# A change to a kernel

A Trainium2 kernel in raw Bass. Each change is traced through the code before it is run; then its result is given, and at the end why.

## The inputs

From the reference program:

~~~python
D_MODEL = 1024
BATCH = 1
SEQ = 512
DEPTH = 1
HEAD_DIM = 64
NORM_EPS = 1e-6
RWKV_HEADS = 8
RWKV_WIDTH = RWKV_HEADS * HEAD_DIM
LORA_DECAY = 64
LORA_AAA = 64
LORA_GATE = 128
RWKV_COLS = 3 * RWKV_WIDTH + LORA_DECAY + LORA_AAA + LORA_GATE
RWKV_SPLITS = (RWKV_WIDTH, 2 * RWKV_WIDTH, 3 * RWKV_WIDTH,
               3 * RWKV_WIDTH + LORA_DECAY, 3 * RWKV_WIDTH + LORA_DECAY + LORA_AAA)
RWKV_GN_EPS = 64e-5
CONV_WIDTH = 512
CONV_K = 3
CONV_COLS = 3 * CONV_WIDTH
ATTN_GROUPS = ((128, 1), (512, 4), (2048, 16))
HEADS_PER_GROUP = 4
ATTN_HEADS = HEADS_PER_GROUP * len(ATTN_GROUPS)
ATTN_WIDTH = ATTN_HEADS * HEAD_DIM
ATTN_COLS = 3 * ATTN_WIDTH
ATTN_OUT_WIDTH = HEADS_PER_GROUP * HEAD_DIM
ALIBI_MAX_EXP = 8.0
N_BRANCH = 3
GATE_COLS = N_BRANCH * D_MODEL
IN_COLS = RWKV_COLS + CONV_COLS + ATTN_COLS + GATE_COLS
IN_SPLITS = (RWKV_COLS, RWKV_COLS + CONV_COLS, RWKV_COLS + CONV_COLS + ATTN_COLS)
D_FF = ((8 * D_MODEL + 767) // 768) * 256
~~~

The reference program's inputs, by name, type and shape:

~~~text
x: float32 [1, 512, 1024]
norm_mix_pre: float32 [1, 1024]
norm_mix_post: float32 [1, 1024]
norm_ffn_pre: float32 [1, 1024]
norm_ffn_post: float32 [1, 1024]
w_in: float32 [1, 1024, 8704]
rwkv_mu: float32 [1, 1792]
rwkv_w0: float32 [1, 512]
rwkv_w_up: float32 [1, 64, 512]
rwkv_a0: float32 [1, 512]
rwkv_a_up: float32 [1, 64, 512]
rwkv_g_up: float32 [1, 128, 512]
rwkv_k_k: float32 [1, 512]
rwkv_k_a: float32 [1, 512]
rwkv_r_k: float32 [1, 8, 64]
rwkv_ln_w: float32 [1, 512]
rwkv_ln_b: float32 [1, 512]
conv_w: float32 [1, 3, 512]
w_branch: float32 [1, 1280, 1024]
w_out: float32 [1, 1024, 1024]
w_ffn_in: float32 [1, 1024, 5632]
w_ffn_out: float32 [1, 2816, 1024]
~~~

## The kernel

This version passes the check below. Parts that the changes do not touch are left out, as marked.

~~~python
import math
from contextlib import ExitStack
import concourse.bass as bass
from concourse import mybir
def hybrid_layer(nc, x, norm_mix_post, norm_ffn_pre, norm_ffn_post, w_in, rwkv_w_up, rwkv_a_up, rwkv_g_up,
                 rwkv_ln_w, rwkv_ln_b, w_branch, w_out, w_ffn_in, w_ffn_out, x_t, channel_params, out, spill):
    F = mybir.dt.float32
    R = mybir.dt.float32r
    I32 = mybir.dt.int32
    ALU = mybir.AluOpType
    ACT = mybir.ActivationFunctionType
    AX = mybir.AxisListType.X
    P = 128
    SEQ, D = x.shape[1], x.shape[2]
    NT = SEQ // P
    KT = D // P
    HD = 64
    RW = rwkv_ln_w.shape[1]
# ... lines 19 to 27 left out
    FT = w_ffn_out.shape[1] // P
    DFF = FT * P
    RT = 3 * NJ + 2
    GATE0 = w_in.shape[2] - 3 * D
    PROJ_T = GATE0 // P
    CONV_T = 0
    ATT_T = RT + 3 * CJ
    SPILL_CONV, SPILL_ATT, SPILL_GATE = 0, 3 * CJ, PROJ_T - RT
    BT = 2 * NJ + 2
    NORM_EPS, GN_EPS = 1e-6, 64e-5
# ... lines 38 to 42 left out
    SC = 256
    SLOT = KT * SC
    N_RWKV = RT * P // SC
# ... lines 46 to 50 left out
    N_MERGE, N_OUT, N_FIN, N_FOUT = D // SC, KT // 2, FT, FT // 2
# ... lines 52 to 54 left out
    S_FIN = S_OUT + N_OUT
    S_FOUT = S_FIN + N_FIN
    N_SLOTS = S_FOUT + N_FOUT
    C_MU = 0
    C_W0 = C_MU + RT
# ... lines 60 to 64 left out
    C_PRE = C_CONV + 3 * CJ
    C_FPRE = C_PRE + KT
    N_PARAMS = C_FPRE + KT
    N_UNSCALED = 5
    N_WARM = 10
# ... lines 70 to 76 stand in the diff
            return (4 * math.prod(shape[1:]) + 31) // 32 * 32
        def fixed(name, shape, dt=F):
            t = nc.alloc_sbuf_tensor_at(name, shape, dt, offset=top[0])
            top[0] += size(shape)
# ... lines 81 to 95 left out
        lora_up = fixed("lora_up", [P, RW])
        g_up = fixed("g_up", [P, RW])
        params = fixed("params", [P, 68])
        stat = fixed("stat", [P, 64])
# ... lines 100 to 108 left out
        AT_S = up32(RT * PITCH * 4)
        AT_C = up32((RT + CJ) * PITCH * 4)
        AT_Q = up32(ATT_T * PITCH * 4)
# ... lines 112 to 155 left out
        xm, o = arena("xm", [P, RT, P], AT_Q)
# ... lines 157 to 168 left out
        bkd, o = arena("bkd", [P, NJ, 2 * P], o)
# ... lines 170 to 192 left out
        f_hi, o = arena("f_hi", [P, FT, SEQ], 0, R)
        f_lo, o = arena("f_lo", [P, FT, SEQ], o, R)
        x1, o = arena("x1", [P, NT, D], o)
        gain_ffn, o = arena("gain_ffn", [P, D], o)
        f_sig, e = arena("f_sig", [P, SEQ], o)
        f_act, e = arena("f_act", [P, SEQ], e)
        squares, _ = arena("squares", [P, D], o)
        row, _ = arena("row", [P, D], e)
# ... lines 201 to 204 left out
        ps = ctx.enter_context(nc.psum_tensor("ps", [P, 8, SEQ], F))
# ... lines 206 to 210 left out
        def sem(name):
            return ctx.enter_context(nc.semaphore(name))
        raw_loaded = [sem("raw_loaded_even"), sem("raw_loaded_odd")]
        hi_ready, lo_ready, slot_used = sem("hi_ready"), sem("lo_ready"), sem("slot_used")
# ... lines 215 to 229 left out
        xin_loaded, gains_loaded, out_stored = sem("xin_loaded"), sem("gains_loaded"), sem("out_stored")
        gain_ffn_loaded = sem("gain_ffn_loaded")
        dve_chain, act_chain, pool_chain = sem("dve_chain"), sem("act_chain"), sem("pool_chain")
# ... lines 233 to 235 left out
        z_squared, x1_squared = sem("z_squared"), sem("x1_squared")
# ... lines 237 to 264 left out
        y_hi_ready, y_lo_ready = sem("y_hi_ready"), sem("y_lo_ready")
        att_tile_done = sem("att_tile_done")
        att_merged, pair_merged, merged_ready = sem("att_merged"), sem("pair_merged"), sem("merged_ready")
        branch_read = sem("branch_read")
        z_tile_done, z_root, x1_ready = sem("z_tile_done"), sem("z_root"), sem("x1_ready")
# ... lines 270 to 275 stand in the diff
            return proj[:, j0:j0 + n, lo:lo + width]
        def head_of(gi, hh, which):
            rows, j = slice(HD * (hh % 2), HD * (hh % 2) + HD), hh // 2
            return proj[rows, ATT_T + which * AJ + 2 * gi + j, PAD:PAD + SEQ]
        def sort_tokens(ap):
# ... lines 281 to 294 left out
        MT_PAIRS = [(0, 2), (1, 3), (4, 6), (5, 7)]
        mt_bank = lambda h: (1, 2, 3, 1)[[h in pair for pair in MT_PAIRS].index(True)]
# ... lines 297 to 300 left out
        own = [slice(HD * c, HD * c + HD) for c in range(2)]
        other = [own[1], own[0]]
# ... lines 303 to 333 left out
        row_diag = lora_up[:].rearrange("p (t c) -> p t c", t=NT)
        row_ones = chunk_run[:, 0:P]
        z_of = lambda t: ps[:, 2 * t:2 * t + 2].rearrange("p a b -> p (a b)")
# ... lines 337 to 343 left out
            def link(self, ins):
                self.k += 1
                ins.then_inc(self.sem, 1)
                self.eng.wait_ge(self.sem, self.turn * self.per + self.base + self.k)
# ... lines 348 to 355 left out
        def _(sp):
# ... lines 357 to 361 left out
            def load(n, parts):
                b = par(n)
                if not (isinstance(n, int) and n < 2):
                    sp.wait_ge(lo_ready, lo_of(n - 2))
                for dst, src in parts:
                    sp.dma_start(dst, src).then_inc(raw_loaded[b], 16)
# ... lines 368 to 371 left out
            sp.dma_start(params[:, 0:N_PARAMS], channel_params).then_inc(params_loaded, 16)
            xt = x_t.rearrange("(k p) t -> p k t", p=P)
            for i, (k0, k1) in enumerate(PIECES):
                sp.dma_start(x_ct[:, k0:k1], xt[:, k0:k1]).then_inc(piece_loaded[i], 16)
                sp.dma_start(half8(0)[:, k0:k1], wi[0][:, k0:k1]).then_inc(piece_loaded[i], 16)
                sp.dma_start(half8(1)[:, k0:k1], wi[1][:, k0:k1]).then_inc(second_loaded[i], 16)
            sp.dma_start(lora_up[0:HD, :], rwkv_w_up[0]).then_inc(ups_loaded, 16)
            sp.dma_start(lora_up[HD:P, :], rwkv_a_up[0]).then_inc(ups_loaded, 16)
            sp.dma_start(g_up[:], rwkv_g_up[0]).then_inc(ups_loaded, 16)
            sp.dma_start(ln_wb[:, 0], rwkv_ln_w.broadcast_to((P, RW))).then_inc(ln_loaded, 16)
            sp.dma_start(ln_wb[:, 1], rwkv_ln_b.broadcast_to((P, RW))).then_inc(ln_loaded, 16)
# ... lines 383 to 389 left out
            sp.wait_ge(xm_ready.sem, NT)
            for b in range(2):
                sp.wait_ge(spilled[b], 16 * (3 * CJ // 4))
            sp.dma_start(cols(CONV_T, 3 * CJ), sd[:, SPILL_CONV:SPILL_CONV + 3 * CJ]).then_inc(conv_loaded, 16)
# ... lines 394 to 396 left out
            sp.wait_ge(y_ready.sem, NT)
            for b in range(2):
                sp.wait_ge(spilled[b], 16 * ((3 * CJ + 3 * AJ + 3) // 4))
            for which in range(3):
                sp.dma_start(cols(ATT_T + which * AJ, 2), sd[:, SPILL_ATT + which * AJ:SPILL_ATT + which * AJ + 2]).then_inc(win_loaded, 16)
# ... lines 402 to 404 left out
            for which in range(3):
                sp.dma_start(cols(ATT_T + which * AJ + 2, AJ - 2),
# ... lines 407 to 410 left out
            def load_gates(g):
                for br in range(2):
                    sp.dma_start(g_ab[:, g % 2, br], gate[br][:, 2 * g:2 * g + 2]).then_inc(g_ab_loaded[g % 2], 16)
# ... lines 414 to 418 left out
            sp.wait_ge(pv_done, N_PAIRS)
            sp.wait_ge(spilled[1 - last], SPILLED[1 - last])
            sp.wait_ge(spilled[last], SPILLED[last] - 16)
            sp.dma_start(g_att[:, 0:KT // 2], gate[2][:, 0:KT // 2]).then_inc(g_att_loaded[0], 16)
            sp.wait_ge(spilled[last], SPILLED[last])
            sp.dma_start(g_att[:, KT // 2:KT], gate[2][:, KT // 2:KT]).then_inc(g_att_loaded[1], 16)
            load_merge(1)
            sp.wait_ge(y_lo_ready, BT)
            load_gates(0)
            load_gates(1)
            for g in range(2, N_MERGE):
                load_merge(g)
                sp.wait_ge(pair_merged, g - 1)
                load_gates(g)
            for m in range(N_OUT):
                par.b = (S_OUT + m) % 2
                load(S_OUT + m, [(half2(par.b), wo[m])])
                if m == 0:
                    sp.wait_ge(slot_used, S_ATT + 1)
                    sp.dma_start(x_in[:], x[0].rearrange("(t p) d -> p t d", p=P)).then_inc(xin_loaded, 16)
                    sp.dma_start(gain_mix[:], norm_mix_post.broadcast_to((P, D))).then_inc(gains_loaded, 16)
                if m == 1:
                    sp.wait_ge(slot_used, S_OUT)
                    sp.wait_ge(pair_merged, N_MERGE)
                    sp.dma_start(gain_pre[:], norm_ffn_pre.broadcast_to((P, D))).then_inc(gains_loaded, 16)
            sp.dma_start(gain_ffn[:], norm_ffn_post.broadcast_to((P, D))).then_inc(gain_ffn_loaded, 16)
            wf2 = w_ffn_in[0].rearrange("(k p) (half n two c) -> n two half p k c", p=P, c=P, half=2, two=2)
            with sp.Fori(0, N_FIN // 2, 1) as i:
                for b in range(2):
                    par.b = (S_FIN + b) % 2
                    dst = w_raw[:, par.b].rearrange("p (k half c) -> p k half c", k=KT, half=2)
                    load(i * 2 + (S_FIN + b), [(dst[:, :, 0], wf2[i, b, 0]), (dst[:, :, 1], wf2[i, b, 1])])
# ... lines 451 to 457 stand in the diff
            if i is None:
                return value
            return i * (stride // 2 * (32 if n >= S_FIN else 16)) + value
        @block.gpsimd
        def _(pool):
# ... lines 463 to 470 left out
            for i, (k0, k1) in enumerate(PIECES):
                c = slice(k0 * SC, k1 * SC)
# ... lines 473 to 547 left out
        def _(act):
# ... lines 549 to 551 left out
            def high(n, loaded, b):
                act.wait_ge(raw_loaded[b], loaded)
                if not (isinstance(n, int) and n < 2):
                    act.wait_ge(slot_used, n - 1)
                s.copy(w_hi[:, b], w_raw[:, b]).then_inc(hi_ready, 1)
            def root_mean_square(src, junk, c, root, squared, n, done):
                s.activation(junk, src, ACT.Square, accum_out=stat[:, c:c + 1]).then_inc(squared, 1)
                act.wait_ge(squared, n)
                s.activation(stat[:, root:root + 1], stat[:, c:c + 1], ACT.Sqrt, bias=stat[:, S_EPS:S_EPS + 1],
                             scale=1.0 / D).then_inc(done, 1)
            def z_root_of(t, turn, slots):
                if t < NT - 1:
                    act.wait_ge(z_tile_done, turn * (NT - 1) + t + 1)
                else:
                    act.wait_ge(slot_used, slots)
                root_mean_square(z_of(t), squares[:], S_Z + t, (S_SIGMA, S_Z)[turn] + t, z_squared, turn * NT + t + 1, z_root)
# ... lines 568 to 577 left out
            for i, (k0, k1) in enumerate(PIECES):
# ... lines 579 to 581 left out
                for k in range(k0, k1):
                    s.activation(b_hi[:, k], x_ct[:, k], ACT.Copy,
                                 scale=params[:, C_PRE + k:C_PRE + k + 1]).then_inc(b_hi_ready, 1)
                act.wait_ge(second_loaded[i], 16)
                s.copy(w_hi[:, 1, c], w_raw[:, 1, c]).then_inc(second_hi_ready if k1 < KT else hi_ready, 1)
            for k in range(KT):
                if k >= 3:
                    act.wait_ge(sq_added, k - 2)
                s.activation(sq_x[:, k % 2] if k else sq_sum[:], x_ct[:, k], ACT.Square).then_inc(sq_made, 1)
# ... lines 591 to 593 left out
            s.activation(rstd_x[:], ps[:, 6], ACT.Sqrt, bias=stat[:, S_EPS:S_EPS + 1], scale=1.0 / D).then_inc(root_x_ready, 1)
# ... lines 595 to 603 left out
            def rwkv(T):
# ... lines 605 to 609 left out
                def evacuate(q):
# ... lines 611 to 616 left out
                    else:
                        act.wait_ge(slot_used, T * PER_T + (N_RWKV + k + 1))
# ... lines 619 to 629 left out
                def lora_inputs(turn):
                    act.wait_ge(xm_ready.sem, xm_ready.at(turn))
                    s.activation(xm[0:HD, RT - 2], xm[0:HD, RT - 2], ACT.Tanh).then_inc(lora_ready.sem, 1)
                    s.activation(xm[:, RT - 1], xm[:, RT - 1], ACT.Sigmoid).then_inc(gate_ready.sem, 1)
# ... lines 634 to 636 left out
                s.activation(sq[:], kk[:], ACT.Square).then_inc(sq_ready.sem, 1)
# ... lines 638 to 646 left out
                s.activation(sq[:], sq[:], ACT.Sqrt).then_inc(norm_ready.sem, 1)
# ... lines 648 to 653 left out
                s.activation(cum[:], cum[:], ACT.Exp, scale=DECAY).then_inc(exps_ready.sem, 1)
# ... lines 655 to 691 left out
                s.activation(y2[:], y1[:], ACT.Square).then_inc(y_sq.sem, 1)
                need(y_var)
                s.activation(small[:, 48:48 + NH], small[:, 48:48 + NH], ACT.Sqrt).then_inc(y_std.sem, 1)
# ... lines 695 to 701 left out
                dst = y_a[:].rearrange("p j (t c) -> p j t c", c=P)[:, :, T]
# ... lines 703 to 714 left out
            def keep(i):
# ... lines 716 to 720 left out
                else:
                    act.wait_ge(slot_used, n + 1)
# ... lines 723 to 729 left out
            def exponents(u):
                kind, hh = u // HG, u % HG
                act.wait_ge(scores_max, u + 1)
                for t in range(NT):
                    c = slice(2 * P * t + (P if kind == 0 and t == 0 else 0), 2 * P * (t + 1))
                    last = s.activation(p_buf[:, u % 4, c], p_buf[:, u % 4, c], ACT.Exp, bias=less_top(u)[:, t:t + 1],
                                        accum_out=sum_of(kind, t)[:, hh:hh + 1])
# ... lines 737 to 802 left out
            z_root_of(0, 0, S_FIN)
            z_root_of(1, 0, S_FIN)
# ... lines 805 to 807 left out
            z_root_of(2, 0, S_FIN)
            z_root_of(3, 0, S_FIN)
# ... lines 810 to 814 left out
            def ffn_in(i):
                for b in range(2):
# ... lines 817 to 822 left out
                    dst = f_hi[:].rearrange("p (n two) t -> p n two t", two=2)
                    s.copy(dst[:, i, b], f_act[:]).then_inc(f_hi_ready, 1)
            with act.Fori(0, N_FIN // 2 - 1, 1) as i:
                ffn_in(i)
# ... lines 827 to 849 stand in the diff
            link(v.tensor_scalar(params[:, C_OMKA:C_OMKA + NJ], params[:, C_KA:C_KA + NJ], -1.0, 1.0, ALU.mult, ALU.add))
            pre = [params[:, C_PRE + k:C_PRE + k + 1] for k in range(KT)]
            for k in range(KT):
                dve.wait_ge(b_hi_ready, k + 1)
                v.scalar_tensor_tensor(out=b_lo[:, k], in0=x_ct[:, k], scalar=pre[k], in1=b_hi[:, k].bitcast(F),
                                       op0=ALU.mult, op1=ALU.subtract).then_inc(b_lo_ready, 1)
                for i, (k0, k1) in enumerate(PIECES):
                    if k == k1 - 1:
                        c = slice(k0 * SC, k1 * SC)
# ... lines 859 to 865 left out
            link(v.memset(proj[:, 0:RT, 0:PAD], 0.0))
            for k in range(1, KT):
# ... lines 868 to 870 left out
                v.tensor_tensor(sq_sum[:], sq_sum[:], sq_x[:, k % 2], ALU.add).then_inc(sq_added, 1)
# ... lines 872 to 874 left out
            def unscaled_out(n):
                dve.wait_ge(slot_used, n + 1)
# ... lines 877 to 883 left out
            MIXED_AFTER = {N_RWKV - 3: (0, 2 * NJ), N_RWKV - 2: (2 * NJ, 3 * NJ), N_RWKV - 1: (3 * NJ, RT)}
            def mix_tokens(T, j0, j1):
# ... lines 886 to 890 left out
                if j3 > j0:
                    to = xm[:, j0:j3].rearrange("p (q two j) t -> p q two j t", two=2, j=NJ // 2)
                    parts.append((to[:, :, 0], [shifted(lo, 0, 2)[:, :, 0] for lo in (PAD - 1, PAD)]))
                    for b in range(2):
                        parts.append((to[:, :, 1, :, HD * b:HD * b + HD], [shifted(lo, 1 - b, 2 - b)[:, :, 1] for lo in (PAD - 1, PAD)]))
                if j1 > j3:
                    parts.append((xm[:, j3:j1], [proj[:, j3:j1, lo + T * P:lo + T * P + P] for lo in (PAD - 1, PAD)]))
                for dst, (before, now) in parts:
                    last = v.tensor_tensor(dst, before, now, ALU.subtract)
                link(last)
                link(v.tensor_tensor(xm[:, js], xm[:, js], over(params[:, C_MU + j0:C_MU + j1], (P, j1 - j0, P)), ALU.mult))
                for dst, (before, now) in parts:
                    last = v.tensor_tensor(dst, dst, now, ALU.add)
                return last
            slope = [2.0 ** (-8.0 * (a + 1) / (HG * NG)) for a in range(HG * NG)]
            def window_bias():
# ... lines 907 to 911 left out
                for hh in range(HG):
                    last = v.scalar_tensor_tensor(out=bias_win[:, hh], in0=dist_f[:], scalar=-slope[hh],
                                                  in1=mask_f[:], op0=ALU.mult, op1=ALU.add)
# ... lines 915 to 940 left out
            for n in range(2, N_RWKV):
                if n < N_UNSCALED:
                    unscaled_out(n)
                else:
                    dve.wait_ge(slot_used, n + 1)
# ... lines 946 to 984 left out
            def rwkv(T):
# ... lines 986 to 1025 left out
                for c in range(2):
                    to = small[:, 64 + 8 * c:72 + 8 * c].rearrange("p (j h) -> p j h", h=2)
# ... lines 1028 to 1049 left out
                def first(lv):
                    return first_half[lv](tt[:]).rearrange("p h n b -> p (h n) b")
                link(masked(0, first_half[0](wt[:])))
                v.tensor_tensor(first(0), first(0), qb[:].rearrange("p h (n b) -> p (h n) b", b=1),
                                ALU.add).then_inc(pairs_ready.sem, 1)
# ... lines 1055 to 1062 left out
                for lv in range(1, LEVELS - 1):
# ... lines 1064 to 1072 left out
                    for a, hs, to, landed in LANDED:
                        dst = first_half[lv](tt[to, hs]).rearrange("p h n b -> p (h n) b")
# ... lines 1075 to 1090 left out
                else:
                    mix_tokens(T + 1, 0, RT).then_inc(xm_ready.sem, 1)
# ... lines 1093 to 1116 left out
                v.tensor_scalar(small[:, 48:48 + NH], small[:, 48:48 + NH], 1.0 / HD, GN_EPS, ALU.mult, ALU.add).then_inc(y_var.sem, 1)
# ... lines 1118 to 1203 left out
            for j in range(2):
# ... lines 1205 to 1208 left out
                v.tensor_tensor(y_c[:, j], y_c[:, j], term, ALU.add).then_inc(y_c_ready, 1)
            dve.wait_ge(y_c_ready, 2)
            low_parts(2 * NJ, BT)
            for k in range(KT):
# ... lines 1213 to 1215 left out
                else:
                    dve.wait_ge(slot_used, S_ATT + 1)
                v.tensor_tensor(merged[:, k], ps[:, k % 4], g_att[:, k], ALU.mult).then_inc(att_merged, 1)
            dve.wait_ge(att_merged, KT)
            for g in range(N_MERGE):
                dve.wait_ge(slot_used, S_MERGE[g] + 1)
# ... lines 1222 to 1243 left out
            def z_with_gains(t):
                dve.wait_ge(z_squared, t + 1)
                link(v.tensor_tensor(z_gained[:, t % 2], z_of(t), gain_both[:], ALU.mult))
            def widened(t):
                dve.wait_ge(z_root, t + 1)
                for half in range(2):
                    c = slice(half * SEQ, (half + 1) * SEQ)
                    v.scalar_tensor_tensor(out=x1_wide[:, t, c], in0=x_gained[:, t, c], scalar=sigma(t), in1=z_gained[:, t % 2, c],
                                           op0=ALU.mult, op1=ALU.add).then_inc(wide_ready, 1)
# ... lines 1253 to 1258 left out
            def z_to_x1(t):
                link(v.tensor_tensor(x1[:, t], z_of(t), gain_mix[:], ALU.mult))
            def x1_of(t):
                link(v.reciprocal(z_rstd(t), sigma(t)))
                v.scalar_tensor_tensor(out=x1[:, t], in0=x1[:, t], scalar=z_rstd(t), in1=x_in[:, t],
                                       op0=ALU.mult, op1=ALU.add).then_inc(x1_ready, 1)
# ... lines 1265 to 1291 left out
            def ffn_in(i):
                for b in range(2):
                    n = i * 2 + b
                    bank = (S_FIN + b) % 2 * 2
                    dve.wait_ge(slot_used, n + S_FIN + 1)
# ... lines 1297 to 1303 left out
                    lo_ = f_lo[:].rearrange("p (n two) t -> p n two t", two=2)
                    hi_ = f_hi[:].rearrange("p (n two) t -> p n two t", two=2)
                    v.tensor_tensor(lo_[:, i, b], f_act[:], hi_[:, i, b].bitcast(F), ALU.subtract).then_inc(f_lo_ready, 1)
                    dve.wait_ge(f_lo_ready, n + 1)
            ch.loop(2)
            with dve.Fori(0, N_FIN // 2, 1) as i:
                ch.begin(i)
# ... lines 1311 to 1318 stand in the diff
            def three(dst, w0, w1, a0, a1, first, last):
                t_.matmul(dst, w0, a0, start=first, stop=False)
                t_.matmul(dst, w0, a1, start=False, stop=False)
                return t_.matmul(dst, w1, a0, start=False, stop=last)
            def part_ready(n, q):
                pe.wait_ge(lo_ready, lo_of(n, q))
            def by_channel(n, b, bank, ahi, alo, col_tiles=(0, 1)):
                wh = w_hi[:, b].rearrange("p (k c) -> p k c", k=KT)
                wl = w_lo[:, b].rearrange("p (k c) -> p k c", k=KT)
                for m in col_tiles:
                    c = slice(m * P, (m + 1) * P)
                    for k in range(KT):
                        if m == 0 and k % 2 == 0:
# ... lines 1332 to 1343 stand in the diff
                        last = three(ps[:, 2 * t + half], ahi(k)[:, s_], alo(k)[:, s_], wh[:, k, c], wl[:, k, c],
                                     first and k == 0, final and k == 1)
                return last
            def turn_wide(t):
                for half in range(2):
# ... lines 1349 to 1351 left out
                    for k in range(KT // 2):
                        c = slice((4 * half + k) * P, (4 * half + k + 1) * P)
                        last = t_.transpose(ps[:, turn_bank(t, half), k * P:(k + 1) * P], x1_wide[:, t, c], ident[:])
                    last.then_inc(turned, 1)
            def first_slots(n, ks, col_tiles):
                wh, wl = [w[:, n].rearrange("p (k c) -> p k c", k=KT) for w in (w_hi, w_lo)]
                for k in ks:
# ... lines 1359 to 1363 left out
            for _ in range(N_WARM):
                t_.matmul(ps[:, 7, 0:P], all_ones[:], all_ones[:], start=True, stop=True)
            TOGETHER = 4
            for i, (k0, k1) in enumerate(PIECES):
# ... lines 1368 to 1371 left out
                for k in range(k0, k1):
                    pe.wait_ge(b_lo_ready, k + 1)
                    last = first_slots(0, (k,), range(2))
                if i < TOGETHER:
                    pe.wait_ge(second_lo_ready, i + 1)
                    first_slots(1, range(k0, k1), range(2))
            last.then_inc(slot_used, 1)
            late = range(PIECES[TOGETHER][0], KT)
            pe.wait_ge(lo_ready, lo_of(1))
            first_slots(1, late, range(2)).then_inc(slot_used, 1)
            pe.wait_ge(sq_added, KT - 1)
            t_.matmul(ps[:, 6], all_ones[:], sq_sum[:], start=True, stop=True).then_inc(sum_done, 1)
            for n in range(2, N_RWKV):
# ... lines 1385 to 1388 left out
                ahi, alo = (b_hi, b_lo) if n < N_UNSCALED else (a_hi, a_lo)
                by_channel(n, n % 2, 2 * (n % 3), ahi, alo).then_inc(slot_used, 1)
            pe.wait_ge(consts_ready, 1)
            pe.wait_ge(ups_loaded, 48)
            def rwkv(T):
                def need(sig_, k=0):
                    pe.wait_ge(sig_.sem, sig_.at(T, k))
                def heads(t, h):
                    r = slice(HD * (h % 2), HD * (h % 2) + HD)
                    return t[r, h // 2]
                def part(h, half):
                    return ps[own[lands(h, half)], h // 4, h % 4 * (HD // 2):(h % 4 + 1) * (HD // 2)]
                steps = iter(range(2 * PER_T * KT * 3))
                def fill_steps(count):
                    for _ in range(count):
# ... lines 1404 to 1413 left out
                        last = t_.matmul(ps[:, 6 + half], w[:, kt, half * P:(half + 1) * P], a,
                                         start=(kt == 0 and step == 0), stop=(kt == KT - 1 and step == 2))
                        if kt == KT - 1 and step == 2:
                            last.then_inc(slot_used if half else first_tile, 1)
                def fill(count):
                    fill_steps(3 * count)
                def loras(turn):
# ... lines 1421 to 1428 stand in the diff
                    t_.matmul(ps[:, 2], xm[:, RT - 1], g_up[:], start=True, stop=True).then_inc(g_done.sem, 1)
                if T == 0:
                    fill(10)
                    loras(0)
# ... lines 1433 to 1436 left out
                t_.matmul(ps[:, 3], head_ones[:], sq[:].rearrange("p j t -> p (j t)"), start=True, stop=True).then_inc(ssq_done.sem, 1)
                fill(28 if T == 0 else 30)
                need(ops_ready)
                for dst, src in ((4, bkd[:, :, 0:P]), (5, bkd[:, :, P:2 * P]), (0, xm[:, 2 * NJ:3 * NJ])):
                    for j in range(NJ):
                        last = t_.transpose(ps[:, dst, j * P:(j + 1) * P], src[:, j], ident[:])
                last.then_inc(toks_done.sem, 1)
                need(g_ready)
                for j in range(NJ):
# ... lines 1446 to 1457 stand in the diff
                need(rk_ready)
                need(pairs_ready)
                y_of = lambda r, h, b: ps[r, y_bank(h, b), h // 2 * HD:(h // 2 + 1) * HD]
                for h in range(NH):
                    for half in range(2):
                        col = NJ * HD + h // 2
                        last = t_.matmul(ps[own[half], 3 + h % 2, col:col + 1], heads(rk, h)[:, own[half]],
                                         head_ones[own[h % 2], HD * (h % 2):HD * (h % 2) + 1], start=True, stop=True)
                last.then_inc(bonus_done.sem, 1)
                for h, half in FOUR_TILES:
                    last = t_.matmul(ps[own[lands(h, half)], h // 4, h % 4 * HD:(h % 4 + 1) * HD], mt[own[half], h, 2 - half],
                                     tt[own[half], h], start=True, stop=True)
                last.then_inc(excess_done.sem, 1)
                for h in range(NH):
                    for b in range(2):
                        t_.matmul(y_of(other[b], h, b), mt[own[b], h, 1 + b], uv[own[b], b, h], start=(h < 2), stop=False,
                                  skip_group_check=True)
                fill_steps(8)
                for lv in range(1, LEVELS - 1):
                    need(excess_turned, lv - 1)
                    for h, half in FOUR_TILES:
                        last = t_.matmul(part(h, half), wt[own[half], h], qb[own[half], h], start=True, stop=True)
# ... lines 1480 to 1482 left out
                for h, half in FOUR_TILES:
                    last = t_.matmul(part(h, half), mt[own[half], h, 2 - half], tt[own[half], h, 0:HD // 2], start=True, stop=True)
# ... lines 1485 to 1487 left out
                for h, half in TILES:
                    last = t_.matmul(ps[HD * half:HD * half + HD // 2, h // 4, h % 4 * (HD // 2):(h % 4 + 1) * (HD // 2)],
                                     qb[own[half], h], wt[own[half], h, HD // 2:HD], start=True, stop=True)
# ... lines 1491 to 1493 left out
                for c in range(2):
# ... lines 1495 to 1498 left out
                    for h in range(NH):
                        b = at(h, c)
                        for half in range(2):
                            col = b * P + half * HD
                            last = t_.matmul(y_of(own[half], h, b), heads(ar, h)[:, col:col + HD], state[own[h % 2], h // 2, h % 2],
# ... lines 1504 to 1508 left out
                    for h in HEADS:
                        ru = other[at(h, c)]
                        lands_at = own[at(h, c)] if h % 2 else ru
                        last = t_.matmul(ps[lands_at, h % 2, h // 2 * HD:(h // 2 + 1) * HD], wt[ru, h], xs[ru, h], start=True, stop=True)
# ... lines 1513 to 1515 left out
                    for h in range(NH):
                        r, b = own[h % 2], at(h, c)
                        last = t_.matmul(ps[r, 1, h // 2 * HD:(h // 2 + 1) * HD], bk_tok[:, b, h // 2, r], uv[:, b, h],
                                         start=True, stop=True)
                    last.then_inc(s_done.sem, 1)
                    for h in HEADS:
                        b = at(h, c)
                        last = t_.matmul(y_of(own[b], h, b), mt[:, h, 3 * b], uv[:, b, h], start=False, stop=True,
# ... lines 1524 to 1537 left out
                for j in range(NJ):
                    last = t_.transpose(ps[:, 5, j * P:(j + 1) * P], y1[:, 2 * j:2 * j + 2].rearrange("p h v -> p (h v)"), ident[:])
# ... lines 1540 to 1543 left out
            def fill_left(count):
                for _ in range(count):
# ... lines 1546 to 1558 left out
                    last = t_.matmul(ps[:, LEFT_BANK[i]], w[:, kt, half * P:(half + 1) * P], a,
                                     start=(kt == 0 and step == 0), stop=(kt == KT - 1 and step == 2))
                    if kt == KT - 1 and step == 2:
                        last.then_inc(slot_used if half else first_tile, 1)
            def turn_values(t0, bank):
                for t in range(t0, t0 + 2):
                    vt = cols(ATT_T + 2 * AJ + t)[:, 0]
                    for blk in range(NT):
                        last = t_.transpose(ps[:, bank + t - t0, blk * P:(blk + 1) * P], vt[:, blk * P:(blk + 1) * P], ident[:])
                    last.then_inc(v_turned, 1)
            def scores(p):
                kind, j = p // 2, p % 2
                if p >= 1:
# ... lines 1572 to 1584 stand in the diff
                if u >= 1:
                    pe.wait_ge(probs_t_ready, u)
                for i, (n, k, g) in enumerate(blocks(u // HG)):
                    last = t_.transpose(ps[:, 4 + i // 4, i % 4 * P:(i % 4 + 1) * P],
                                        p_buf[:, u % 4, in_scores(u // HG, n, k, g)], ident[:])
                last.then_inc(probs_turned, 1)
            def outputs(p):
# ... lines 1592 to 1598 left out
                for i, (n, k, g) in enumerate(bl):
                    for e in range(2):
                        rows = slice(HD * e, HD * e + HD)
                        vt = cols(ATT_T + 2 * AJ + 2 * g + j)[:, 0, k * P + HD * e:k * P + HD * e + HD]
                        last = t_.matmul(ps[rows, 6, n * P:(n + 1) * P], vt, pt_buf[:, e, i * P:(i + 1) * P],
# ... lines 1604 to 1642 left out
            for kind in range(NK):
                for t in range(NT):
                    c = (kind * NT + t) * HG
                    last = t_.transpose(ps[0:SUMS + HG, kind, t * P:(t + 1) * P], small[:, c:c + SUMS + HG], ident[:])
# ... lines 1647 to 1677 left out
            merge(0, MERGE[4:]).then_inc(slot_used, 1)
# ... lines 1679 to 1682 left out
            for m in range(KT):
# ... lines 1684 to 1690 left out
                last.then_inc(att_tile_done if m < KT - 1 else slot_used, 1)
            for g in range(1, N_MERGE):
                merge(g, MERGE).then_inc(slot_used, 1)
            def out_unit(m, t, ks=(0, 1)):
                return by_token(S_OUT + m, (S_OUT + m) % 2, lambda k: a_hi[:, 2 * m + k], lambda k: a_lo[:, 2 * m + k],
                                m == 0, m == N_OUT - 1, t, ks, ready=t != (2 if m == 0 else 0))
            for m in range(N_OUT - 2):
# ... lines 1698 to 1702 left out
                last.then_inc(slot_used, 1)
# ... lines 1704 to 1708 left out
            out_unit(m, 0).then_inc(z_tile_done, 1)
            out_unit(m - 1, 2)
            out_unit(m, 1).then_inc(z_tile_done, 1)
            turn_wide(0)
            out_unit(m - 1, 3).then_inc(slot_used, 1)
            out_unit(m, 2, (0,))
            turn_wide(1)
            out_unit(m, 2, (1,)).then_inc(z_tile_done, 1)
            out_unit(m, 3).then_inc(slot_used, 1)
            def first_ffn(tokens, col, ks):
# ... lines 1719 to 1721 left out
                c = slice(col * P, (col + 1) * P)
                for k in ks:
                    if tokens.start == 0 and col == 0 and k % 2 == 0:
                        part_ready(S_FIN, k // 2)
                    last = three(ps[:, 2 * b + col, tokens], wh[:, k, c], wl[:, k, c], a_hi[:, k, tokens], a_lo[:, k, tokens],
# ... lines 1727 to 1738 left out
            first_ffn(late, 1, range(KT)).then_inc(slot_used, 1)
# ... lines 1740 to 1742 left out
            for t in range(NT):
                last = t_.matmul(ps[:, 4, t * P:(t + 1) * P], row_ones, row_diag[:, t], start=True, stop=True)
            last.then_inc(rows_spread, 1)
            by_channel(n, par, 2 * par, a_hi, a_lo, (1,)).then_inc(slot_used, 1)
            def ffn_in(i):
                for b in range(2):
# ... lines 1749 to 1751 left out
                    by_channel(n + S_FIN, par, 2 * par, a_hi, a_lo).then_inc(slot_used, 1)
            with pe.Fori(1, N_FIN // 2, 1) as i:
                ffn_in(i)
            pe.wait_ge(f_read, N_FIN - 1)
            last_pair = (S_FOUT - 1) % 2
            for m in range(N_FOUT):
                pe.wait_ge(f_lo_ready, 2 * m + 2)
# ... lines 1759 to 1766 stand in the diff
_INS = ["x", "norm_mix_post", "norm_ffn_pre", "norm_ffn_post", "w_in", "rwkv_w_up", "rwkv_a_up", "rwkv_g_up", "rwkv_ln_w", "rwkv_ln_b",
        "w_branch", "w_out", "w_ffn_in", "w_ffn_out", "x_t", "channel_params"]
_PARAMS = ["rwkv_mu", "rwkv_w0", "rwkv_a0", "rwkv_k_k", "rwkv_k_a", "rwkv_r_k", "conv_w", "norm_mix_pre", "norm_ffn_pre"]
def kernel(**inputs):
# ... lines 1771 to 1788 left out
~~~

## The check

Each version is built for the chip and then run in the instruction-level simulator with its race detector on. The run must end, and the outputs must be finite and agree with the reference within bounds. A version can fail by a data race, a semaphore race, a deadlock, NaN or inf, wrong values, a read of memory that it has not written, or a refusal by the build. The simulator fills memory that was never written with NaN and refuses most reads of bytes that still belong to an earlier tile.

## Change 1, to the kernel above

~~~diff
--- before.py
+++ after.py
@@ -70,7 +70,7 @@
     PIECES = [(0, 1), (1, 2), (2, 3), (3, 4), (4, 6), (6, KT)]
     C_OMKA = 64
     C_BLOCK = 62
-    S_X, S_SIGMA, S_Z, S_EPS, S_SCRAP = 0, 8, 16, 60, 56
+    S_X, S_SIGMA, S_Z, S_EPS, S_SCRAP, S_HALF = 0, 8, 16, 60, 56, 48
     with ExitStack() as ctx:
         top = [(nc.sbuf_base + 127) // 128 * 128]
         def size(shape):
@@ -270,6 +270,7 @@
         f_gate_ready, f_read = sem("f_gate_ready"), sem("f_read")
         silu_sig, f_act_ready, f_hi_ready, f_lo_ready = sem("silu_sig"), sem("f_act_ready"), sem("f_hi_ready"), sem("f_lo_ready")
         row_ready = sem("row_ready")
+        z_half_done, half_squared, half_bias = sem("z_half_done"), sem("half_squared"), sem("half_bias")
         SPILLED = [16 * sum(1 for n in range(N_RWKV, N_WIN) if (n - N_RWKV) % 2 == b) for b in range(2)]
         block = ctx.enter_context(nc.Block())
         def cols(j0, n=1, lo=PAD, width=SEQ):
@@ -451,7 +452,15 @@
             for m in range(N_FOUT):
                 par.b = (S_FOUT + m) % 2
                 load(S_FOUT + m, [(half2(par.b), wd[m])])
-            sp.wait_ge(out_stored, 16 * NT)
+            to = out[0].rearrange("(t p) d -> p t d", p=P)
+            for t in range(NT - 1):
+                sp.wait_ge(row_ready, t + 1)
+                sp.dma_start(to[:, t], x1[:, t]).then_inc(out_stored, 16)
+            for half in range(2):
+                sp.wait_ge(row_ready, NT + half)
+                c = slice(half * SEQ, (half + 1) * SEQ)
+                sp.dma_start(to[:, NT - 1, c], x1[:, NT - 1, c]).then_inc(out_stored, 16)
+            sp.wait_ge(out_stored, 16 * (NT + 1))
         def raw_value(n, i=None, stride=2):
             extra = sum(1 for m in range(S_FIN, min(n + 1, S_FOUT)) if m % 2 == n % 2)
             value = 16 * (n // 2 + n % 2 + extra)
@@ -827,23 +836,29 @@
             ffn_in(N_FIN // 2 - 1)
             for m in range(N_FOUT - 2):
                 high(S_FOUT + m + 2, raw_value(S_FOUT + m + 2), (S_FOUT + m) % 2)
-            for t in range(NT + 1):
-                if t < NT:
-                    z_root_of(t, 1, N_SLOTS)
-                if t > 0:
-                    act.wait_ge(row_ready, t)
-                    act.dma_start(out[0].rearrange("(t p) d -> t p d", p=P)[t - 1], x1[:, t - 1]).then_inc(out_stored, 16)
+            s.activation(stat[:, S_SCRAP:S_SCRAP + 1], stat[:, S_EPS:S_EPS + 1], ACT.Sqrt)
+            for t in range(NT - 1):
+                z_root_of(t, 1, N_SLOTS)
+            t = NT - 1
+            act.wait_ge(z_half_done, 1)
+            s.activation(squares[:, 0:SEQ], z_of(t)[:, 0:SEQ], ACT.Square, accum_out=stat[:, S_HALF:S_HALF + 1]).then_inc(half_squared, 1)
+            act.wait_ge(slot_used, N_SLOTS)
+            s.activation(squares[:, SEQ:D], z_of(t)[:, SEQ:D], ACT.Square, accum_out=stat[:, S_Z + t:S_Z + t + 1]).then_inc(z_squared, 1)
+            act.wait_ge(z_squared, 2 * NT)
+            act.wait_ge(half_bias, 1)
+            s.activation(stat[:, S_Z + t:S_Z + t + 1], stat[:, S_Z + t:S_Z + t + 1], ACT.Sqrt, bias=stat[:, S_HALF + 1:S_HALF + 2],
+                         scale=1.0 / D).then_inc(z_root, 1)
         @block.vector
         def _(dve):
             v = nc.vector
             ch = Chain(dve, dve_chain)
             link = ch.link
-            def add_normed(t, xin, gain, dst, done):
+            def root_inverted(t):
                 dve.wait_ge(z_root, NT + t + 1)
                 link(v.reciprocal(stat[:, S_Z + t:S_Z + t + 1], stat[:, S_Z + t:S_Z + t + 1]))
-                link(v.scalar_tensor_tensor(out=row[:], in0=z_of(t), scalar=stat[:, S_Z + t:S_Z + t + 1], in1=gain[:],
-                                            op0=ALU.mult, op1=ALU.mult))
-                v.tensor_tensor(dst[:, t], xin[:, t], row[:], ALU.add).then_inc(done, 1)
+            def row_out(t, c):
+                v.scalar_tensor_tensor(out=x1[:, t, c], in0=row[:, c], scalar=stat[:, S_Z + t:S_Z + t + 1], in1=x1[:, t, c],
+                                       op0=ALU.mult, op1=ALU.add).then_inc(row_ready, 1)
             v.memset(stat[:, S_EPS:S_EPS + 1], NORM_EPS).then_inc(eps_ready, 1)
             v.memset(all_ones[:], 1.0).then_inc(ones_ready, 1)
             dve.wait_ge(params_loaded, 16)
@@ -1311,8 +1326,24 @@
                 ffn_in(i)
             ch.end(N_FIN // 2)
             dve.wait_ge(gain_ffn_loaded, 16)
-            for t in range(NT):
-                add_normed(t, x1, gain_ffn, x1, row_ready)
+            for t in range(NT - 1):
+                dve.wait_ge(z_squared, NT + t + 1)
+                if t > 0:
+                    dve.wait_ge(row_ready, t)
+                link(v.tensor_tensor(row[:], z_of(t), gain_ffn[:], ALU.mult))
+                root_inverted(t)
+                row_out(t, slice(0, D))
+            t, halves = NT - 1, (slice(0, SEQ), slice(SEQ, D))
+            dve.wait_ge(row_ready, t)
+            dve.wait_ge(half_squared, 1)
+            v.tensor_tensor(row[:, halves[0]], z_of(t)[:, halves[0]], gain_ffn[:, halves[0]], ALU.mult)
+            v.tensor_scalar(stat[:, S_HALF + 1:S_HALF + 2], stat[:, S_HALF:S_HALF + 1], 1.0 / D, NORM_EPS,
+                            ALU.mult, ALU.add).then_inc(half_bias, 1)
+            dve.wait_ge(z_squared, 2 * NT)
+            link(v.tensor_tensor(row[:, halves[1]], z_of(t)[:, halves[1]], gain_ffn[:, halves[1]], ALU.mult))
+            root_inverted(t)
+            for c in halves:
+                row_out(t, c)
         @block.tensor
         def _(pe):
             t_ = nc.tensor
@@ -1332,12 +1363,12 @@
                             part_ready(n, k // 2)
                         last = three(ps[:, bank + m], wh[:, k, c], wl[:, k, c], ahi[:, k], alo[:, k], k == 0, k == KT - 1)
                 return last
-            def by_token(n, b, ahi, alo, first, final, t, ks=(0, 1), ready=False):
+            def by_token(n, b, ahi, alo, first, final, t, ks=(0, 1), ready=False, halves=range(2)):
                 wh = w_hi[:, b].rearrange("p (k c) -> p k c", k=2)
                 wl = w_lo[:, b].rearrange("p (k c) -> p k c", k=2)
                 s_ = slice(t * P, (t + 1) * P)
                 for k in ks:
-                    for half in range(2):
+                    for half in halves:
                         if not ready:
                             part_ready(n, 2 * k + half)
                         c = slice(half * SEQ, (half + 1) * SEQ)
@@ -1421,8 +1452,10 @@
                     pe.wait_ge(lora_ready.sem, lora_ready.at(turn))
                     for j in range(NJ):
                         c = slice(j * P, (j + 1) * P)
-                        for half in range(2):
-                            last = t_.matmul(ps[:, half, c], lora_up[own[half], c], xm[own[half], RT - 2], start=True, stop=True)
+                        for side in range(2):
+                            for half in range(2):
+                                last = t_.matmul(ps[own[side], half, c], lora_up[own[half], c][:, own[side]], xm[own[half], RT - 2],
+                                                 start=True, stop=True)
                     last.then_inc(z_done.sem, 1)
                 def gate(turn):
                     pe.wait_ge(gate_ready.sem, gate_ready.at(turn))
@@ -1446,12 +1479,12 @@
                     if j == 2:
                         fill(4)
                         need(mt_ready, 0)
-                    for c in range(2):
+                    for c, side in ((0, 0), (0, 1), (1, 0), (1, 1)):
                         for h in (2 * j, 2 * j + 1):
-                            col = j % 2 * 2 * P + c * P
-                            last = t_.matmul(ps[:, mt_bank(h), col:col + P], heads(bkd, h)[:, c * P:(c + 1) * P],
+                            col, kb = j % 2 * 2 * P + c * P, c * P + side * HD
+                            last = t_.matmul(ps[own[side], mt_bank(h), col:col + P], heads(bkd, h)[:, kb:kb + HD],
                                              heads(ar, h)[:, c * P:(c + 1) * P], start=True, stop=True)
-                            if c == 1 and j % 2:
+                            if c == 1 and side == 1 and j % 2:
                                 last.then_inc(mt_done.sem, 1)
                 need(toks_ready)
                 fill_steps(19)
@@ -1572,13 +1605,13 @@
                     pe.wait_ge(scores_read, p)
                 for n in range(NT):
                     for gi in ((0,) if kind == 0 else (1, 2)):
-                        for e in range(2):
+                        for side, e in ((0, 0), (0, 1), (1, 0), (1, 1)):
                             q, k = head_of(gi, 2 * j + e, 0), head_of(gi, 2 * j + e, 1)
                             k0 = max(0, n - 1) if kind == 0 else n
                             c0 = 2 * P * n + (P if kind == 0 and n == 0 else 0) + (P * (gi - 1) if kind else 0)
-                            width = (n + 1 - k0) * P
-                            dst = ps[:, 2 * e + c0 // SEQ, c0 % SEQ:c0 % SEQ + width]
-                            last = t_.matmul(dst, q[:, n * P:(n + 1) * P], k[:, k0 * P:(n + 1) * P], start=True, stop=True)
+                            width, q0 = (n + 1 - k0) * P, n * P + side * HD
+                            dst = ps[own[side], 2 * e + c0 // SEQ, c0 % SEQ:c0 % SEQ + width]
+                            last = t_.matmul(dst, q[:, q0:q0 + HD], k[:, k0 * P:(n + 1) * P], start=True, stop=True)
                 last.then_inc(scores_done, 1)
             def turn_probs(u):
                 pe.wait_ge(probs_ready, u + 1)
@@ -1759,8 +1792,13 @@
                 for i, t in enumerate((2, 3, 1 - last_pair, last_pair) if m == 0 else range(NT)):
                     if m == 0 and t == last_pair:
                         pe.wait_ge(f_read, N_FIN)
-                    last = by_token(S_FOUT + m, (S_FOUT + m) % 2, lambda k: f_hi[:, 2 * m + k], lambda k: f_lo[:, 2 * m + k],
-                                    m == 0, m == N_FOUT - 1, t, ready=i > 0)
+                    unit = lambda halves: by_token(S_FOUT + m, (S_FOUT + m) % 2, lambda k: f_hi[:, 2 * m + k], lambda k: f_lo[:, 2 * m + k],
+                                                   m == 0, m == N_FOUT - 1, t, ready=i > 0, halves=halves)
+                    if m == N_FOUT - 1 and t == NT - 1:
+                        unit((0,)).then_inc(z_half_done, 1)
+                        last = unit((1,))
+                    else:
+                        last = unit(range(2))
                     if m == N_FOUT - 1 and t < NT - 1:
                         last.then_inc(z_tile_done, 1)
                 last.then_inc(slot_used, 1)
~~~

### Trace

1. The hunks in order.
 - Constants: `S_HALF` = 48, a column of `stat` [P, 64].
 - Three new semaphores: `z_half_done`, `half_squared`, `half_bias`.
 - SP: output stores move here, five DMAs from `x1`, gated on `row_ready`, counted on `out_stored`.
 - ACT tail: a scrap Sqrt, `z_root_of` for t = 0..2, then t = 3 in two halves (banks 6 and 7).
 - DVE tail: `add_normed` replaced by `root_inverted` and `row_out`; `row` is computed earlier.
 - PE: `by_token` gains `halves`; the LoRA, `mt` and score matmuls are split into 64-partition outputs; the last FFN-out unit is split.

2. Names and columns. `stat[:, 48:50]` lies inside 64 columns, apart from 0.., 8..11, 16..19, 56 and 60. The printed `small[:, 48:48 + NH]` is another tensor. Uses of `stat` in unprinted lines cannot be checked. Column 48 is written by ACT's accumulator before `half_squared`, and column 49 by DVE before `half_bias`; both are written before being read.

3. LoRA split. Output `ps[own[side], half, c]`, stationary `lora_up[own[half], c][:, own[side]]` is [64, 64], moving `xm[own[half], RT - 2]` is [64, 128], giving [64, 128]. Side 1 gives channels 64..127 of block c on partitions 64..127, the rows the 128-wide matmul gave. Could two row tiles hit one bank? Row tile `half` writes bank `half` only, so tile 0 uses bank 0 and tile 1 uses bank 1. The Trainium skill's PSUM page permits different column tiles in one bank and forbids different row tiles; only the permitted case arises. Every group is one matmul with `start=True`, so cleared bits lose no partial sum.

4. `mt` split. For j=0, c=1, side=1, h=0: `kb` = 192, columns 192..255 of the `bkd` head, output partitions 64..127 of bank 1, columns 128..255. That is the lower half of the old product. h=1 goes to bank 2. For j=2, h=4 goes to bank 3 and h=5 to bank 1, which heads 0 and 2 used with the other row tile; `need(mt_ready, 0)` at j == 2 still stands between them. `mt_done` increments at c=1, side=1, j odd: two per odd j, four in all, as with the old condition. For h=2 the increment sits on its last matmul, and TensorE matmuls complete in program order, so side 0 has landed. Nothing later in that j writes h=2's bank.

5. Scores. `q0` = n·128 + side·64; the stationary slice is 64 queries and the output `ps[own[side], 2 * e + c0 // SEQ, ...]`. kind 0, n=0: c0 = 128, width 128. n=1: c0 = 256, width 256, ending at 512. n=3: c0 = 768, bank 2e+1, columns 256..511. kind 1, n=3, gi=2: c0 = 896, columns 384..511. Row tile e keeps banks 2e and 2e+1, so no bank has two row tiles. `scores_done` is attached to the final matmul, (side 1, e 1), and in-order completion covers the others.

6. Last FFN unit. D_FF = 2816, FT = 22, N_FOUT = 11. At m = 10 the token order is 0,1,2,3. `unit((0,))` runs k = 0,1 on bank 6 with stop at k=1; its last matmul carries `z_half_done`. `unit((1,))` then fills bank 7 and carries `slot_used`. Is a `part_ready` wait lost? t=3 has i=3, so `ready` is true, and t=0 waited for all four parts with `halves=range(2)`. The `unit` lambda is called inside its own iteration, so m and t are current. `out_unit` passes positionally through `ks`, unaffected.

7. ACT tail counts. `z_squared` is 4 after turn 0, then 5, 6, 7 from t=0..2. `z_tile_done` waits are 4, 5, 6 against three earlier plus three new increments. The t=3 second half makes `z_squared` 8, which ACT and DVE await as `2 * NT`. `z_root` goes 5, 6, 7, then 8, matching `NT + t + 1`. `squares` is rewritten for t=3 after ACT waited for `z_squared` 7 within `root_mean_square`. It also overlaps `f_sig` and `f_act` exactly (2048 + 2048 bytes). Their readers ended earlier: PE's last m needs `f_lo_ready` 22, and ACT's own `f_hi` copy fed that. The scrap Sqrt reads `S_EPS`, long ready, and writes column 56, outside the live columns of this tail.

8. Arithmetic for t=3: bias = half0/D + eps, then sqrt(half1/D + bias), the same mean square up to rounding. ACT waits on `half_bias` 1, incremented by DVE after `half_squared`. Can that be circular? DVE reaches it after `row_ready` 3, which needs `z_root` 7, issued by ACT before t=3. ACT's half 0 needs only PE. No cycle.

9. Bank collisions in the tail. For t < 3 DVE waits `z_squared` NT+t+1, so ACT's read of banks 2t, 2t+1 is complete; ACT's Sqrt afterwards touches only SBUF. Meanwhile ACT may read the next tile's banks. For t=3 DVE reads bank 6 after `half_squared`, while PE or ACT uses bank 7. DVE reads bank 7 only after `z_squared` 8. No two engines share a bank.

10. DVE hazards. `row` is overwritten at t=1, 2 after `row_ready` 1, 2, and at t=3 after 3, so earlier `row_out` reads have finished. The half-0 product at t=3 is not linked. Is its read by `row_out` ordered? Two linked instructions follow, and the VectorE queue is strict FIFO, so a completion wait on the later half-1 product covers it; the same shape appears in `mix_tokens`, where only `last` is linked. The reciprocal is linked before both `row_out` calls. The two halves of `x1` are disjoint. Each product has one PSUM input, legal for VectorE. gain × z, then × rstd + x1, equals the former expression reordered.

11. SP. `row_ready` becomes 1, 2, 3 for rows and 4, 5 for the halves; SP waits 1..3, then `NT + half` = 4, 5. `out_stored` totals 16·5 = 80, awaited as `16 * (NT + 1)`. Several DMAs share it, but only the full sum is awaited. Removing the ACT stores removes ACT's `row_ready` waits: did they protect anything? ACT writes `squares` and `stat` columns for the next t, neither of which the DVE row computation of t shares. SP reaches the stores after the final weight loads, none of which depend on stores. Slices `to[:, 3, c]` and `x1[:, 3, c]` are both [128, 512].

12. Weighing. No printed line shows a fault. The riskiest new access is the DVE read of bank 6 beside ACT and PE, closed by `dve.wait_ge(half_squared, 1)` and the bank split; next come the column-tiled matmuls, where in the LoRA and score splits each row tile keeps its own bank, and in the `mt` split `need(mt_ready, 0)` stands between the two row tiles on bank 1. What remains is unseen use of `stat` column 48 or 49. The version is expected to pass.

Verdict before the run: it passes the check (chance of passing: 88 in 100).

### Result

The version passed the check.

## Why change 1 passed

A near version failed with a data race:

~~~text
PsumBankConflict: PSUM bank conflict (core 0): Activation READ(ps) and the earlier DVE READ(ps) both use PSUM bank 0, partitions 0-31, and nothing orders them: the earlier instruction is DVE instruction #718 and engine Activation is only synchronized with DVE instructions through #717.
Prior Instruction I-2479 : DVE TensorTensor wait:S[z_tile_done]>=4 out=[dt.float32@row_144_set:[[1024, 128], [1, 1024]]] in=[dt.float32@ps_set:[[4096, 128], [1, 1024]], dt.float32@gain_ffn_140_set:[[1024, 128], [1, 1024]]] op=AluOpType.mult  update:S[dve_chain]++1
[cut]
~~~

From that version to this one:

~~~diff
--- before.py
+++ after.py
@@ -1328,5 +1328,5 @@
             dve.wait_ge(gain_ffn_loaded, 16)
             for t in range(NT - 1):
-                dve.wait_ge(z_tile_done, (NT - 1) + t + 1)
+                dve.wait_ge(z_squared, NT + t + 1)
                 if t > 0:
                     dve.wait_ge(row_ready, t)
@@ -1336,10 +1336,9 @@
             t, halves = NT - 1, (slice(0, SEQ), slice(SEQ, D))
             dve.wait_ge(row_ready, t)
-            dve.wait_ge(z_half_done, 1)
+            dve.wait_ge(half_squared, 1)
             v.tensor_tensor(row[:, halves[0]], z_of(t)[:, halves[0]], gain_ffn[:, halves[0]], ALU.mult)
-            dve.wait_ge(half_squared, 1)
             v.tensor_scalar(stat[:, S_HALF + 1:S_HALF + 2], stat[:, S_HALF:S_HALF + 1], 1.0 / D, NORM_EPS,
                             ALU.mult, ALU.add).then_inc(half_bias, 1)
-            dve.wait_ge(slot_used, N_SLOTS)
+            dve.wait_ge(z_squared, 2 * NT)
             link(v.tensor_tensor(row[:, halves[1]], z_of(t)[:, halves[1]], gain_ffn[:, halves[1]], ALU.mult))
             root_inverted(t)
~~~

The fragile place is the FFN tail, where ACT squares `z_of(t)` and DVE multiplies the same PSUM banks by `gain_ffn`. The change moved the DVE product ahead of the wait on `z_root`, so another wait must keep the two reads apart. For t = 0..2 that is `dve.wait_ge(z_squared, NT + t + 1)`: 5, 6, 7, each incremented by the Square of that tile. For t = 3, `half_squared` covers bank 6 and `z_squared` at `2 * NT` = 8 covers bank 7.

The near version waited on `z_tile_done` instead. At t = 0 the value is (4 - 1) + 0 + 1 = 4, which the message prints on the DVE TensorTensor. `z_root_of(0, 1, N_SLOTS)` waits for the same 4, so PE released both engines onto banks 0 and 1 together. The message names an Activation read of bank 0; it is likely tile 0's Square. The t = 3 waits `z_half_done` and `slot_used` left the same gap on banks 6 and 7 (not run to that point). Before the change, `add_normed` waited on `z_root`, which follows the Square.

The deciding rule is in the message and in the Trainium skill's PSUM page, which agree: two engines may not touch one bank and quadrant at once, two reads included.

On a chip. No chip run of this version is shown, and a pass in the simulator leaves that open.

The trace in hindsight. The forecast was right. Step 9 decided it: it ties the DVE product for t < 3 to `z_squared` NT+t+1 and splits t = 3 between `half_squared` for bank 6 and `z_squared` 8 for bank 7. Step 7 supplies the counts, and they recompute: `z_squared` 5, 6, 7, 8 and `z_tile_done` 4, 5, 6. The doubt about unseen uses of `stat` columns 48 and 49, in steps 2 and 12, rested on left-out lines; the pass shows no failure from it in the simulator. The column-tile splits of steps 3 to 5 also ran without a reported conflict.

To carry over. When a PSUM read is moved earlier on one engine, check that its new wait shows the other engine's read of that bank complete, and not merely the matmul that releases both readers.
